# A change to a kernel

A Trainium2 kernel in raw Bass. Each change is traced through the code before it is run; then its result is given, and at the end why.

## The inputs

From the reference program:

~~~python
D_MODEL = 1024
BATCH = 1
SEQ = 256
DEPTH = 2
D_MIX = D_MODEL
D_FF = 2816
NSA_HEADS = 8
NSA_KV_GROUPS = 2
NSA_HEAD_DIM = 64
NSA_GROUP_SIZE = NSA_HEADS // NSA_KV_GROUPS
NSA_OUT = NSA_HEADS * NSA_HEAD_DIM
NSA_KV_DIM = NSA_KV_GROUPS * NSA_HEAD_DIM
CMP_BLOCK = 32
CMP_STRIDE = 16
SLC_BLOCK = 64
SLC_TOPK = 8
WINDOW = 512
Q_BLOCK = 128
POOL_WINDOWS = (2, 4, 8, 16)
POOL_GROUPS = 4
POOL_GROUP_DIM = 64
POOL_DIM = POOL_GROUPS * POOL_GROUP_DIM
GLA_HEADS = 4
GLA_KEY_DIM = 32
GLA_VAL_DIM = 64
GLA_GATE_RANK = 16
GLA_TAU = 16.0
GLA_CHUNK = 64
GLA_QK = GLA_HEADS * GLA_KEY_DIM
GLA_OUT = GLA_HEADS * GLA_VAL_DIM
IN_SPLITS = (NSA_OUT, NSA_KV_DIM, NSA_KV_DIM, NSA_KV_DIM, NSA_KV_DIM, NSA_KV_DIM, NSA_KV_DIM,
             3 * NSA_HEADS, POOL_DIM, GLA_QK, GLA_QK, GLA_OUT, GLA_GATE_RANK, GLA_OUT)
D_IN = NSA_OUT + 6 * NSA_KV_DIM + 3 * NSA_HEADS + POOL_DIM + 2 * GLA_QK + 2 * GLA_OUT + GLA_GATE_RANK
ALPHA = (2.0 * DEPTH) ** 0.25
LN_EPS = 1e-5
def setup_inputs(seed=0):
    out = dict(first_inputs(seed))
    for name, value in second_inputs(seed + 1).items():
        if name != "x":
            out[name + "_2"] = value
    return out
def setup_inputs(seed=0):
    import zlib
    import numpy as np
    out = dict(_drawn_inputs(seed))
    spreads = {}
    factors = {'gla_ba': 4.08, 'gla_norm_g': 3.192}
    for name, (base, spread) in spreads.items():
        noise = np.random.default_rng([zlib.crc32(name.encode()), seed]).standard_normal(out[name].shape)
        drawn = base * np.exp(spread * noise) if base else spread * noise
        out[name] = __import__('jax').numpy.asarray(drawn.astype(out[name].dtype))
    for name, factor in factors.items():
        out[name] = (out[name] * factor).astype(out[name].dtype)
    return out
~~~

## The kernel

This version passes the check below. Parts that the changes do not touch are left out, as marked.

~~~python
from contextlib import ExitStack
import math
import concourse.bass as bass
from concourse import mybir
F32 = mybir.dt.float32
F32R = mybir.dt.float32r
ALU = mybir.AluOpType
ACT = mybir.ActivationFunctionType
AX = mybir.AxisListType
P = 128
D = 1024
KT = D // P
SEQ = 256
TT = SEQ // P
# ... lines 15 to 28 left out
NSA_Q, NSA_KC, NSA_VC, NSA_KS, NSA_VS, NSA_KW, NSA_VW = 0, 512, 640, 768, 896, 1024, 1152
# ... lines 30 to 34 left out
        self.sem, self.per = ctx.enter_context(nc.semaphore(name)), per
# ... lines 36 to 38 left out
class Chain:
    def __init__(self, eng, sem):
        self.eng, self.sem, self.n = eng, sem, 0
    def mark(self, ins):
        self.n += 1
        ins.then_inc(self.sem, 1)
        return self.n
    def wait(self, n=None):
        self.eng.wait_ge(self.sem, self.n if n is None else n)
    def link(self, ins):
        self.mark(ins)
        self.wait()
# ... lines 51 to 89 left out
def weight_plan(w):
    plan, start = [], {}
    for l in range(DEPTH):
        for j in range(2):
            if j == 1:
                start["mix", l] = len(plan)
                wi = w["w_in"][l]
                heads = lambda f0: [(NSA_Q + f0, 64), (NSA_Q + f0 + 256, 64), (NSA_Q + f0 + 64, 64), (NSA_Q + f0 + 320, 64)]
                twice = lambda c0: [(c0, 64), (c0, 64), (c0 + 64, 64), (c0 + 64, 64)]
                for pieces in ([(NSA_VS, P), (NSA_VW, P)], [(POOL_U, 256)], [(GLA_K, P), (NSA_GATE, 24), (GLA_A, 16)], [(GLA_Q, 256)],
                               twice(NSA_KC), twice(NSA_VC), [(NSA_KS, P), (NSA_KW, P)], heads(0), heads(128), [(GLA_V, 256)],
# ... lines 101 to 134 left out
for _name, _n in (("ident", P), ("upto", P), ("after", P), ("causal", 3 * P), ("cmp_mask", 2 * N_CMP), ("has_cmp", 2)):
# ... lines 136 to 138 left out
def shape_constants():
# ... lines 140 to 146 left out
    put("ident", s == t)
# ... lines 148 to 150 left out
    put("causal", np.concatenate([tri, np.zeros((P, P)), tri], 1))
# ... lines 152 to 162 left out
    row, col = np.arange(P)[:, None] % CHUNK, np.arange(CHUNK)[None, :]
# ... lines 164 to 167 left out
    heads = ((np.arange(P) // 32)[:, None] == (np.arange(256) // 64)[None, :])
# ... lines 169 to 172 left out
    return {
# ... lines 174 to 176 left out
        "const_heads": heads.astype(np.float32),
# ... lines 178 to 181 left out
def two_block_model(nc, w, out):
# ... lines 183 to 190 left out
    def sb(name, shape, dt=F32):
# ... lines 192 to 211 left out
    ps = ctx.enter_context(nc.psum_tensor("ps", [P, 8, 512], F32))
    c_at = {name: slice(a, b) for name, (a, b) in CONST_AT.items()}
    ident = consts[:, c_at["ident"]]
# ... lines 215 to 309 left out
    def features_product(pe, n, bank, tiles=2, xpass=None, between=None):
# ... lines 311 to 327 left out
    def gates_turned(pe, src, bank, c):
        for t in range(TT):
            last = nc.tensor.transpose(ps[:, bank, c + 16 * t:c + 16 * t + 16], src[:, t * P:(t + 1) * P], ident[0:16, 0:16])
        return last
    def tokens_part(pe, n, bank, t, half, width=CW):
# ... lines 333 to 337 left out
    def tokens_product(pe, n, bank, width=CW, between=None):
# ... lines 339 to 352 left out
    def open_stage(pe, n, edge):
        src, xpass = edge["src"], edge["xpass"]
        turned_set = lambda e: pe.wait_ge(aT_lo_set.sem, aT_lo_set.count(xpass, e))
        if not edge["early"]:
            turn_tile(pe, edge, 0, 1 if edge.get("begun") else 0)
# ... lines 358 to 439 left out
    def turn_hidden(pe, hid, s, bank):
        pe.wait_ge(hid_made, hid + 1)
        h = hidden_buffer(s).rearrange("p (t c) -> p t c", t=TT)
        for ft in range(2):
            for t in range(TT):
                last = nc.tensor.transpose(ps[:, bank, ft * SEQ + t * P:ft * SEQ + (t + 1) * P], h[:, t, ft * P:(ft + 1) * P], ident)
# ... lines 446 to 557 left out
    def turn_bank(pe, src, t, half, scaled=False):
        for q in range(4):
# ... lines 560 to 563 left out
            else:
                last = nc.tensor.transpose(o, tile, ident)
# ... lines 566 to 594 left out
    def norm_vector(dve, q, scale, xpass, n_last, pre):
        ch = Chain(dve, dve_chain)
        ch.n = dve_steps[0]
        def summed_up(t, a):
            c = slice(512 * a, 512 * a + 512)
            wait_y(dve, q, 2 * t + a, n_last)
            ch.link(nc.vector.scalar_tensor_tensor(out=Z[:, t, c], in0=ps[:, 2 * t + a, :], scalar=scale / ALPHA, in1=x[:, t, c],
                                                   op0=ALU.mult, op1=ALU.add))
        def spread(t, a):
            ch.mark(nc.vector.bn_stats(stats[:, t, a, :], Z[:, t, 512 * a:512 * a + 512]))
        def normed(t):
            ch.wait()
            ch.link(nc.vector.bn_aggr(mv[:, t, :], stats[:, t, :, :].rearrange("p a b -> p (a b)")))
# ... lines 608 to 613 left out
            for c in halves:
                ch.mark(nc.vector.scalar_tensor_tensor(out=Z[:, t, c], in0=Z[:, t, c], scalar=mv[:, t, 0:1], in1=gb[:, 0, c],
# ... lines 616 to 661 left out
    def norm_pool(pool, q):
# ... lines 663 to 670 left out
        pool.dma_start(gb[:, 0, :], w["ln_g"][l, j:j + 1, :].to_broadcast([P, D])).then_inc(gain_landed, 16)
        pool.dma_start(gb[:, 1, :], w["ln_b"][l, j:j + 1, :].to_broadcast([P, D])).then_inc(gain_landed, 16)
# ... lines 673 to 753 left out
    scored = signal("nsa_scored", 8)
# ... lines 755 to 760 left out
    HEADS = [f + 4 * g for f in range(4) for g in range(2)]
    def mix_loads(pool, l):
# ... lines 763 to 780 left out
        load(gla_g, w["gla_norm_g"][l:l + 1, :].to_broadcast([P, 256]))
# ... lines 782 to 785 left out
    def mix_tensor(pe, l, edge):
# ... lines 787 to 797 left out
        def decay_input():
            by_dve(0)
            for t in range(TT):
                last = nc.tensor.transpose(ps[0:16, 3, t * P:(t + 1) * P], gka[:, t, 152:168], ident)
# ... lines 802 to 819 left out
                last = nc.tensor.matmul(ps[:, 3, SEQ + t * P:SEQ + (t + 1) * P], consts[:, c_at["after"]], la[:, s],
                                        start=True, stop=True)
# ... lines 822 to 863 left out
        def gla_output_turned():
            pe.wait_ge(gla_o.sem, gla_o.count(l, 0))
            for f in range(2):
                for t in range(TT):
                    last = nc.tensor.transpose(ps[:, 7, f * SEQ + t * P:f * SEQ + (t + 1) * P],
                                               o_gla[:, t * 256 + f * P:t * 256 + (f + 1) * P], ident)
            last.then_inc(gla_turned.sem, 1)
        def scores(f):
            if f:
                pe.wait_ge(peaked.sem, peaked.count(l, 2 * f - 1))
            for k, (keys, more) in enumerate(((k_sel, N_CMP), (k_win, 0))):
                for t in range(TT):
                    for g in range(2):
# ... lines 877 to 879 left out
                        if k and t:
                            last.then_inc(scored.sem, 1)
        def turned_over(e):
            E = probs(e)
# ... lines 884 to 886 left out
            for b in range(2):
                for q in range(3):
                    nc.tensor.transpose(ps[:, 4 + b, q * P:(q + 1) * P], E[:, 384 * b + q * P:384 * b + (q + 1) * P], ident)
                last = nc.tensor.transpose(ps[0:N_CMP, 4 + b, 384:512], E[:, 768 + N_CMP * b:768 + N_CMP * (b + 1)], ident)
# ... lines 891 to 908 left out
        pair = lambda t, r: t[:, 2 * r:2 * r + 2, :].rearrange("p k s -> p (k s)")
        def rows(r, k, t):
            if t == 0:
                pe.wait_ge(mixT_lo.sem, mixT_lo.count(l, r))
            rows_tile(pe, n1 + r, pair(aT_hi, k), pair(aT_lo, k), t, first=r == 0)
# ... lines 914 to 966 left out
        last_rows(pe, [(n1 + 2, pair(aT_hi, 3), pair(aT_lo, 3), lambda: pe.wait_ge(mixT_lo.sem, mixT_lo.count(l, 2))),
                       (n1 + 3, pair(aT_hi, 1), pair(aT_lo, 1), lambda: pe.wait_ge(mixT_lo.sem, mixT_lo.count(l, 3)))], 3 * l + 1, 3 * l + 1)
# ... lines 969 to 972 left out
    def mix_scalar(act, l):
        n0, n1 = start["mix", l], start["mix_out", l]
        ch = Chain(act, act_chain)
        ch.n = act_steps[0]
        def projected(u):
            act.wait_ge(weights_used, n0 + u + 1)
        def exps(e):
            E, st = probs(e), stat[:, e % 2, :]
            act.wait_ge(peaked.sem, peaked.count(l, e))
            for k, s in enumerate(PART):
                last = nc.scalar.activation(E[:, s], E[:, s], ACT.Exp, bias=st[:, 6 + k:7 + k], scale=0.125,
# ... lines 984 to 1005 left out
        nc.scalar.activation(tanh_g, gka[:, :, 128:152], ACT.Tanh, scale=0.5).then_inc(gate_tanh.sem, 1)
# ... lines 1007 to 1010 left out
        ch.link(nc.scalar.activation(absz, ps[:, 4, 0:SEQ], ACT.Abs))
        ch.link(nc.scalar.activation(absz, absz, ACT.Exp, scale=-1.0))
# ... lines 1013 to 1015 left out
        nc.scalar.activation(E1, ps[:, 3, 0:SEQ], ACT.Exp, scale=1.0 / 16).then_inc(b_exp.sem, 1)
        nc.scalar.activation(E2, ps[:, 3, 0:SEQ], ACT.Exp, scale=-1.0 / 16).then_inc(b_exp.sem, 1)
        nc.scalar.activation(E3, ps[:, 3, SEQ:512], ACT.Exp, scale=1.0 / 16).then_inc(b_exp.sem, 1)
# ... lines 1019 to 1066 left out
    def mix_vector(dve, l):
        n0, n1 = start["mix", l], start["mix_out", l]
        ch = Chain(dve, dve_chain)
        ch.n = dve_steps[0]
        causal, cmpm = consts[:, c_at["causal"]], consts[:, c_at["cmp_mask"]]
        def projected(u):
            dve.wait_ge(weights_used, n0 + u + 1)
        def compress_blocks(v):
            for r in range(2):
                rows = slice(64 * r, 64 * r + 64)
                nc.vector.tensor_tensor(
                    blocks[rows, v, :, :].rearrange("p j (g n) -> p j g n", g=2), window_view(ps[rows, 1 + v, :], r),
                    cmp_pe[rows, v, :].unsqueeze(2).unsqueeze(3).to_broadcast([64, 16, 2, N_CMP]), ALU.add).then_inc(mix_dve.sem, 1)
# ... lines 1080 to 1086 left out
        def head_gates():
            dve.wait_ge(gate_tanh.sem, gate_tanh.count(l, 0))
            tg = tanh_g.rearrange("p t (h b) -> p h b t", b=3)
            for k, b in enumerate((1, 2, 0)):
                m = ch.mark(nc.vector.tensor_scalar(gate[:, :, k, :], tg[:, :, b, :], 0.5, 0.5, ALU.mult, ALU.add))
            ch.wait(m)
            ch.mark(nc.vector.tensor_tensor(gate[:, :, 2, :], gate[:, :, 2, :],
                                            consts[:, c_at["has_cmp"]].unsqueeze(1).to_broadcast([P, 8, 2]), ALU.mult))
        def decayed_queries_keys():
# ... lines 1096 to 1103 left out
            for t in range(TT):
                last = nc.vector.tensor_tensor(
                    q_heads[:, t, :].rearrange("p (h s) -> p h s", h=4),
                    qtT[:, t * P:(t + 1) * P].unsqueeze(1).to_broadcast([P, 4, P]),
                    head_mask.rearrange("p (h v) -> p h v", h=4)[:, :, 0:1].to_broadcast([P, 4, P]), ALU.mult)
            last.then_inc(qk_set.sem, 1)
        def gla_scores():
            for t in range(TT):
                dve.wait_ge(at_done.sem, at_done.count(l, t))
                nc.vector.tensor_tensor(att[:, t, :].rearrange("p (h s) -> p h s", h=4),
                                        ps[:, 6 + t, :].rearrange("p (h s) -> p h s", h=4),
                                        consts[:, c_at["upto"]].unsqueeze(1).to_broadcast([P, 4, P]),
# ... lines 1116 to 1131 left out
        def gla_squares():
            dve.wait_ge(gla_sq.sem, gla_sq.count(l, 0))
            ch.link(nc.vector.tensor_reduce(ss_gla, sq.rearrange("p (h v) -> p h v", v=64), AX.X, ALU.add))
            nc.vector.tensor_scalar(ss_gla, ss_gla, 1.0 / 64, RMS_EPS, ALU.mult, ALU.add).then_inc(gla_ss.sem, 1)
            ch.link(nc.vector.tensor_tensor(o_gla.rearrange("p (t c) -> p t c", t=2), ps[:, 7, :].rearrange("p (t c) -> p t c", t=2),
                                            gla_g.unsqueeze(1).to_broadcast([P, 2, 256]), ALU.mult))
        def gla_output():
            dve.wait_ge(mix_act.sem, mix_act.count(l, 6))
            ch.link(nc.vector.tensor_tensor(o_gla, o_gla, gr, ALU.mult))
            dve.wait_ge(gla_rs.sem, gla_rs.count(l, 0))
            oh = o_gla.rearrange("p (h v) -> p h v", v=64)
            nc.vector.tensor_tensor(oh, oh, rs_gla.unsqueeze(2).to_broadcast([P, 8, 64]), ALU.mult).then_inc(gla_o.sem, 1)
# ... lines 1144 to 1147 left out
        def peaks(e):
            E, st = probs(e), stat[:, e % 2, :]
            b0 = 2 * (e % 2)
            dve.wait_ge(scored.sem, scored.count(l, e))
# ... lines 1152 to 1157 left out
            mask = [causal[:, 0:P], causal[:, P:384]] * 2 + [cmpm[:, 0:N_CMP], cmpm[:, N_CMP:2 * N_CMP]]
            for k in range(6):
                m = ch.mark(nc.vector.tensor_tensor_reduce(out=E[:, PART[k]], in0=src[k], in1=mask[k], scale=1.0,
# ... lines 1161 to 1164 left out
        def weights(e):
            E, st, h = probs(e), stat[:, e % 2, :], HEADS[e]
            dve.wait_ge(exped.sem, exped.count(l, e))
            ch.link(nc.vector.reciprocal(st[:, 18:24], st[:, 12:18]))
            ch.link(nc.vector.tensor_tensor(st[:, 18:24], st[:, 18:24], gate[:, h, :, :].rearrange("p b t -> p (b t)"), ALU.mult))
            for k, s in enumerate(PART):
                last = nc.vector.tensor_scalar(E[:, s], E[:, s], st[:, 18 + k:19 + k], None, ALU.mult)
                if k < 5:
                    ch.mark(last)
# ... lines 1174 to 1261 left out
    def x_squares(act, q, t):
        if t == 0:
            wait_x(act, q, 0)
            nc.scalar.activation(junk[:, 0, :], x[:, 0, :], ACT.Square, scale=1.0 / ROOT_D, accum_out=ss2[:, 0:1]).then_inc(pre_sq.sem, 1)
            return
        for half in range(2):
# ... lines 1268 to 1272 left out
            nc.scalar.activation(junk[:, 1, c], x[:, 1, c], ACT.Square, scale=1.0 / ROOT_D,
                                 accum_out=(ss_half, ss2[:, 1:2])[half]).then_inc(pre_sq.sem, 1)
    def mlp_squares(act, q, t):
        wait_x(act, q, t)
        nc.scalar.activation(junk[:, t, :], x[:, t, :], ACT.Square, scale=1.0 / ROOT_D, accum_out=ss2[:, t:t + 1]).then_inc(mlp_sq.sem, 1)
# ... lines 1278 to 1291 left out
    def token_factors(dve, q, t=0):
        dve.wait_ge(pre_rs.sem, pre_rs.count(q // 2, t))
        nc.vector.tensor_scalar(diag[t], ident, rs2[:, t:t + 1], None, ALU.mult).then_inc(pre_done.sem, 1)
# ... lines 1295 to 1297 left out
    def load_pre_gain(pool, q):
# ... lines 1299 to 1302 left out
        pool.dma_start(pre_g, w["norm_g_2"][q // 2, 2 * (q % 2):2 * (q % 2) + 1, :].to_broadcast([P, D])).then_inc(pre_gain.sem, 16)
# ... lines 1304 to 1342 left out
    def addnorm_vector(dve, a, xpass, n_last):
        ch = Chain(dve, dve_chain)
        ch.n = dve_steps[0]
        following = xpass is not None
        dve.wait_ge(add_gain.sem, 16 * (a + 1))
        def weighted_y(t, half):
# ... lines 1349 to 1355 left out
            ch.mark(nc.vector.scalar_tensor_tensor(out=Z[:, t, c], in0=ps[:, b, :], scalar=ROOT_D, in1=gb[:, 1, c],
# ... lines 1357 to 1363 left out
        def added_weighted(t):
# ... lines 1365 to 1367 left out
            for half in range(2):
# ... lines 1369 to 1377 left out
                else:
                    ch.link(last)
# ... lines 1380 to 1423 left out
    def addnorm_pool(pool, a):
# ... lines 1425 to 1427 left out
        pool.dma_start(gb[:, 1, :], w["norm_g_2"][a // 2, 1 + 2 * (a % 2):2 + 2 * (a % 2), :].to_broadcast([P, D])).then_inc(add_gain.sem, 16)
# ... lines 1429 to 1438 left out
    HN = 8
# ... lines 1440 to 1458 left out
    def head_squares_vector(dve, i, ch, g, factor, scale=None):
        part, squares, product = output_group(i, g)
        ss = head_ss(i, g)
        ch.mark(nc.vector.tensor_tensor(product, part, factor, ALU.mult))
        dve.wait_ge(out_sq, squares_count(i, g))
        ch.link(nc.vector.tensor_reduce(ss.rearrange("p (t h) -> p t h", t=part.shape[1]), squares, AX.X, ALU.add))
        if scale is not None:
            ch.link(nc.vector.tensor_tensor(ss, ss, scale, ALU.mult))
        nc.vector.tensor_scalar(ss, ss, 1.0 / P, RMS_EPS, ALU.mult, ALU.add).then_inc(out_ss, 1)
    def head_norm_vector(dve, i, ch, g):
# ... lines 1469 to 1471 left out
        nc.vector.tensor_tensor(part, product, rs.unsqueeze(3).to_broadcast(list(part.shape)), ALU.mult).then_inc(out_set, 1)
# ... lines 1473 to 1476 left out
    def pair_turned_tensor(pe, i, j, bank, xpass):
        pe.wait_ge(out_set, group_count(i, j))
        for a in range(2):
            for t in range(TT):
                last = nc.tensor.transpose(ps[:, bank, a * SEQ + t * P:a * SEQ + (t + 1) * P], M4[:, t, 2 * j + a, :], ident)
# ... lines 1482 to 1513 left out
    def mixer_tensor(pe, i, xpass_out, edge):
        (gdn_tensor, mlstm_tensor, diff_tensor)[i % 3](pe, i, xpass_out, edge)
    def mixer_scalar(act, i, xpass_out):
        ch = Chain(act, act_chain)
        ch.n = act_steps[0]
        (gdn_scalar, mlstm_scalar, diff_scalar)[i % 3](act, i, ch, xpass_out)
        act_steps[0] = ch.n
    def mixer_vector(dve, i, xpass_out):
        ch = Chain(dve, dve_chain)
        ch.n = dve_steps[0]
        (gdn_vector, mlstm_vector, diff_vector)[i % 3](dve, i, ch, xpass_out)
        dve_steps[0] = ch.n
    qT4 = cols(0, 0, 1024).rearrange("p (f s) -> p f s", s=SEQ)
    kT4 = cols(0, 1024, 2048).rearrange("p (f s) -> p f s", s=SEQ)
    v8 = ws[4].rearrange("p (t c) -> p t c", c=D)
    og = ws[5].rearrange("p (t c) -> p t c", c=D)
    tri = param[:, 0:P]
    gate_b = param[:, P:P + 16]
    ml_gain = ws[3][:, 0:D]
    raw_g = small[:, 272:304].rearrange("p (t c) -> p t c", c=16)
    lnf = small[:, 304:320].rearrange("p (t h) -> p t h", h=HN)
    absf = small[:, 320:336].rearrange("p (t h) -> p t h", h=HN)
    Bsum = small[:, 336:352].rearrange("p (t h) -> p t h", h=HN)
    cgate = small[:, 352:368].rearrange("p (t h) -> p t h", h=HN)
    ml_st = small[:, 368:432].rearrange("p (r c) -> p r c", c=16)
    ml_gT = ws[6][0:16, 0:SEQ]
    ml_gates = signal("mlstm_gates_copied", 1)
    ml_gates_turned = signal("mlstm_gates_turned", 1)
    ml_pre = signal("mlstm_gate_biased", 1)
    ml_tanh = signal("mlstm_gate_tanh", 1)
    ml_cap = signal("mlstm_gate_capped", 1)
    ml_ln = signal("mlstm_log_set", 1)
    ml_lf = signal("mlstm_log_forget", 1)
    ml_B = signal("mlstm_running_sum", 1)
    ml_c = signal("mlstm_key_bias", 1)
    ml_act = signal("mlstm_projected", len(ML_ORDER) - 1)
    taken = signal("values_taken", HN)
    def mlstm_parameters(load, i):
        load(tri, w["const_tri"])
        load(gate_b, w["mlstm_gate_b_2"].rearrange("n a h -> n (a h)").to_broadcast([P, 16]))
        load(ml_gain, w["mlstm_norm_g_2"].to_broadcast([P, D]))
    def running_sums(pe, i):
        wait_params(pe, i)
        pe.wait_ge(ml_lf.sem, 1)
        for t in range(TT):
            o = ps[:, 2, HN * t:HN * (t + 1)]
            if t:
                nc.tensor.matmul(o, tri[:, P - 1:P].to_broadcast([P, P]), lnf[:, 0, :], start=True, stop=False)
            last = nc.tensor.matmul(o, tri, lnf[:, t, :], start=(t == 0), stop=True)
        last.then_inc(ml_B.sem, 1)
    ML_SCORES = {5: 0, 6: 1, 7: 2, 8: 3, 9: 4, 10: 5, 11: 6, 12: 7}
    ML_TURN = {u + 2: h for u, h in ML_SCORES.items()}
# ... lines 1566 to 1571 stand in the diff
        else:
            eng.wait_ge(ml_act.sem, ml_act.count(0, u - (u > 2)))
# ... lines 1574 to 1599 stand in the diff
            for h in ML_VALUES.get(u, ())[:1]:
                weighted_values(pe, h, 0)
            if u in ML_TURNED:
                j, bank = ML_TURNED[u]
                if j == 1:
                    pe.wait_ge(peaked.sem, peaked.count(2, HN - 1))
                if j == 2:
                    pe.wait_ge(weighed.sem, weighed.count(2, HN - 1))
                pair_turned_tensor(pe, i, j, bank, xpass)
            for h in ML_VALUES.get(u, ())[1:]:
                weighted_values(pe, h, 0)
        open_stage(pe, n0, edge)
        for u, (kind, j) in list(enumerate(ML_ORDER))[2:]:
            ml_projected(pe, u - 2)
            if kind == "g":
                gates_product(pe, n0 + u, u % 2)
            elif kind in "qk":
                features_product(pe, n0 + u, u % 2, between=gates if u == 3 else None)
            else:
                tokens_product(pe, n0 + u, u % 2)
            after(u)
        ml_projected(pe, 11)
        ml_projected(pe, 12)
        for r in range(4):
            pair_rows(pe, i, r, xpass)
            if r < 3:
                after(13 + r)
    def weights_over(pe, h, turn):
        E = head_probs(h)
        pe.wait_ge(weighed.sem, weighed.count(DEPTH + turn, h))
        if h:
            pe.wait_ge(pT_act.sem, pT_act.count(DEPTH + turn, h - 1))
        for q in range(3):
            last = nc.tensor.transpose(ps[:, 6, q * P:(q + 1) * P], E[:, q * P:(q + 1) * P], ident)
        last.then_inc(p_turned.sem, 1)
    def values_half(h):
        return ps[:, 7, SEQ * (h % 2):SEQ * (h % 2) + SEQ]
    def weighted_values(pe, h, turn):
        T, o = head_turned(h), values_half(h)
        pe.wait_ge(pT_act.sem, pT_act.count(DEPTH + turn, h))
        if h:
            pe.wait_ge(taken.sem, taken.count(turn, h - 1))
        v = slice(h * P, (h + 1) * P)
        nc.tensor.matmul(o[:, 0:P], T[:, 0:P], v8[:, 0, v], start=True, stop=True)
        nc.tensor.matmul(o[:, P:SEQ], T[:, P:SEQ], v8[:, 0, v], start=True, stop=False)
        nc.tensor.matmul(o[:, P:SEQ], T[:, SEQ:384], v8[:, 1, v], start=False, stop=True).then_inc(summed.sem, 1)
    def head_probs(h):
        return cols(6, 1024 * (h % 2), 1024 * (h % 2) + 768)
    def head_turned(h):
        return cols(7, 512 * (h % 2), 512 * (h % 2) + 384)
    def mlstm_scalar(act, i, ch, xpass):
        n0 = start["in", i]
        def projected(u, kind, j):
            act.wait_ge(weights_used, n0 + u + 1)
            b = u % 2
            if kind in "qk":
                c = 512 * j + (1024 if kind == "k" else 0)
                nc.scalar.copy(cols(0, c, c + 512), ps[:, b, :]).then_inc(ml_act.sem, 1)
            elif kind == "v":
                nc.scalar.copy(v8[:, :, CW * j:CW * (j + 1)], ps[:, b, :].rearrange("p (t c) -> p t c", t=TT)).then_inc(ml_act.sem, 1)
            else:
                nc.scalar.activation(og[:, :, CW * j:CW * (j + 1)], ps[:, b, :].rearrange("p (t c) -> p t c", t=TT), ACT.Tanh,
                                     scale=0.5).then_inc(ml_act.sem, 1)
        def exps(h):
            st, E = ml_st[:, h % 4, :], cols(6, 1024 * (h % 2) + 512, 1024 * (h % 2) + 896)
            act.wait_ge(peaked.sem, peaked.count(2, h))
            nc.scalar.activation(E[:, 0:P], E[:, 0:P], ACT.Exp, bias=st[:, 2:3])
            nc.scalar.activation(E[:, P:384], E[:, P:384], ACT.Exp, bias=st[:, 3:4])
            nc.scalar.activation(st[:, 4:6], st[:, 4:6], ACT.Exp).then_inc(exped.sem, 1)
        for u in range(16):
            if u < 13 and u != 2:
                projected(u, *ML_ORDER[u])
            if u == 2:
                act.wait_ge(weights_used, n0 + 3)
                nc.scalar.copy(ml_gT, ps[0:16, 0, 0:SEQ]).then_inc(ml_gates.sem, 1)
            if u == 3:
                act.wait_ge(ml_pre.sem, 1)
                nc.scalar.activation(raw_g[:], raw_g[:], ACT.Tanh, scale=1.0 / 15).then_inc(ml_tanh.sem, 1)
            if u == 3:
                act.wait_ge(ml_cap.sem, 1)
                ch.link(nc.scalar.activation(absf[:], raw_g[:, :, 8:16], ACT.Abs))
                ch.link(nc.scalar.activation(absf[:], absf[:], ACT.Exp, scale=-1.0))
                nc.scalar.activation(absf[:], absf[:], ACT.Ln, bias=1.0).then_inc(ml_ln.sem, 1)
            if u in ML_TURN:
                h = ML_TURN[u]
                act.wait_ge(p_turned.sem, p_turned.count(2, h))
                if h >= 2:
                    act.wait_ge(summed.sem, summed.count(2, h - 2))
                nc.scalar.copy(head_turned(h), ps[:, 6, 0:384]).then_inc(pT_act.sem, 1)
            if u in ML_TURNED:
                pair_turned_scalar(act, *ML_TURNED[u], xpass)
            if u in ML_SCORES:
                exps(ML_SCORES[u])
            if u in ML_PAIR:
                act.wait_ge(taken.sem, taken.count(0, 2 * ML_PAIR[u] + 1))
                head_norm_scalar(act, i, ML_PAIR[u])
            if u:
                split_high(act, n0 + u + 3)
    def mlstm_vector(dve, i, ch, xpass):
        n0 = start["in", i]
        wait_params(dve, i)
        causal = consts[:, c_at["causal"]]
        def peaks(h):
# ... lines 1703 to 1711 stand in the diff
        def weights(h):
            st, b = ml_st[:, h % 4, :], h % 2
            E, Pw = cols(6, 1024 * b + 512, 1024 * b + 896), head_probs(h)
# ... lines 1715 to 1723 stand in the diff
                                                   op0=ALU.mult, op1=ALU.max))
            ch.link(nc.vector.tensor_tensor(st[:, 8:10], st[:, 8:10], st[:, 4:6], ALU.max))
            ch.link(nc.vector.reciprocal(st[:, 10:12], st[:, 8:10]))
        def scaled(h):
            st, o = ml_st[:, h % 4, :], values_half(h)
            dve.wait_ge(summed.sem, summed.count(2, h))
            ch.mark(nc.vector.tensor_scalar(M4[:, 0, h, :], o[:, 0:P], st[:, 10:11], None, ALU.mult))
            nc.vector.tensor_scalar(M4[:, 1, h, :], o[:, P:SEQ], st[:, 11:12], None, ALU.mult).then_inc(taken.sem, 1)
        def pair_gate(j):
            c = slice(CW * j, CW * (j + 1))
            ml_projected(dve, ML_ORDER.index(("o", j)))
            ch.link(nc.vector.tensor_scalar(og[:, :, c], og[:, :, c], 0.5, 0.5, ALU.mult, ALU.add))
            ch.mark(nc.vector.tensor_tensor(og[:, :, c], og[:, :, c], ml_gain[:, c].unsqueeze(1).to_broadcast([P, TT, CW]), ALU.mult))
        for u in range(16):
            if u - 1 in ML_PAIR:
                head_norm_vector(dve, i, ch, ML_PAIR[u - 1])
            if u in ML_SCORES:
                peaks(ML_SCORES[u])
            for h in ML_VALUES.get(u, ())[:1]:
                scaled(h)
            if u in ML_TURNED:
                pair_turned_vector(dve, *ML_TURNED[u], xpass)
            for h in ML_VALUES.get(u, ())[1:]:
                scaled(h)
            if u in ML_SCORES:
                weights(ML_SCORES[u])
            if u in ML_PAIR:
                j = ML_PAIR[u]
                dve.wait_ge(taken.sem, taken.count(0, 2 * j + 1))
                head_squares_vector(dve, i, ch, j, og.rearrange("p t (h v) -> p t h v", v=P)[:, :, 2 * j:2 * j + 2, :])
            if u == 3:
                dve.wait_ge(ml_gates_turned.sem, 1)
                nc.vector.tensor_tensor(raw_g[:], ps[:, 3, 0:32].rearrange("p (t c) -> p t c", t=TT),
                                        gate_b.unsqueeze(1).to_broadcast([P, TT, 16]), ALU.add).then_inc(ml_pre.sem, 1)
                dve.wait_ge(ml_tanh.sem, 1)
                nc.vector.tensor_scalar(raw_g[:], raw_g[:], 15.0, None, ALU.mult).then_inc(ml_cap.sem, 1)
            if u == 3:
                dve.wait_ge(ml_ln.sem, 1)
                dve.wait_ge(ml_cap.sem, 1)
                nc.vector.scalar_tensor_tensor(out=lnf[:], in0=raw_g[:, :, 8:16], scalar=0.0, in1=absf[:], op0=ALU.min,
                                               op1=ALU.subtract).then_inc(ml_lf.sem, 1)
            if u == 4:
                dve.wait_ge(ml_B.sem, 1)
                ch.link(nc.vector.tensor_copy(Bsum[:], ps[:, 2, 0:16].rearrange("p (t h) -> p t h", h=HN)))
                nc.vector.tensor_tensor(cgate[:], raw_g[:, :, 0:8], ps[:, 2, 0:16].rearrange("p (t h) -> p t h", h=HN),
                                        ALU.subtract).then_inc(ml_c.sem, 1)
            if u < 13 and ML_ORDER[u][0] == "o":
                pair_gate(ML_ORDER[u][1])
            if u:
                split_low(dve, n0 + u + 3)
    qk_tok = ws[1].rearrange("p (b t v c) -> p b t v c", b=2, t=TT, v=2)
    qT8 = ws[0].rearrange("p (f s) -> p f s", s=SEQ)
    kT8 = ws[2].rearrange("p (f s) -> p f s", s=SEQ)
    rope = param[:, 0:2 * ROT].rearrange("p (t a c) -> p t a c", t=TT, a=2)
    lam_p = param[:, 32:288]
    df_gain = param[:, 288:416]
    chunk_mask = param[:, 416:800]
    rt = ws[8][:, 0:512].rearrange("p (k t h c) -> p k t h c", k=4, t=TT, c=8)
    df_st = small[:, 400:480].rearrange("p (r c) -> p r c", c=40)
    lam = small[:, 480:488]
    LAMBDA_INIT = 0.8 - 0.6 * math.exp(-0.3 * 2)
    df_act = signal("diff_projected_by_act", 12)
    df_rot = signal("diff_rotated", 4)
    df_turned = signal("diff_qk_turned", 8)
    df_tcopy = signal("diff_qk_turned_copied", 8)
    df_lam = signal("diff_lambda_sums", 1)
    df_lexp = signal("diff_lambda_exps", 1)
    def diff_parameters(load, i):
        load(param[:, 0:2 * ROT], w["const_rope"])
        load(lam_p, w["diff_lambda_2"].rearrange("n a d -> n (a d)").to_broadcast([P, 256]))
        load(chunk_mask, w["const_chunks"])
        load(df_gain, w["diff_norm_g_2"].to_broadcast([P, P]))
    DF_SCORES = {3: 0, 4: 1, 5: 2, 6: 3, 8: 4, 9: 5, 11: 6, 12: 7}
    DF_TURN = {5: 0, 6: 1, 7: 2, 8: 3, 10: 4, 11: 5, 12: 6, 13: 7}
    DF_VALUES = {6: (0,), 7: (1,), 8: (2,), 9: (3,), 11: (4,), 12: (5,), 13: (6, 7)}
    DF_PAIR = {u: hs[-1] // 2 for u, hs in DF_VALUES.items() if hs[-1] % 2}
    DF_QK = {2: 0, 4: 1, 7: 2, 10: 3}
    DF_TURNED = {9: (0, 2), 11: (1, 2), 13: (2, 4), 14: (3, 5)}
    def diff_tensor(pe, i, xpass, edge):
        n0 = start["in", i]
        def scores(h):
            if h % 2 == 0:
# ... lines 1806 to 1815 stand in the diff
            if j:
                pe.wait_ge(df_tcopy.sem, df_tcopy.count(0, 2 * j - 1))
            if j == 3:
                pe.wait_ge(aT_lo_set.sem, aT_lo_set.count(xpass, 0))
            for v in range(2):
                for a in range(2):
                    for t in range(TT):
                        last = nc.tensor.transpose(ps[:, 2 + v, a * SEQ + t * P:a * SEQ + (t + 1) * P],
                                                   qk_tok[:, j % 2, t, v, a * P:(a + 1) * P], ident)
                last.then_inc(df_turned.sem, 1)
        def after(u):
            if u in DF_TURNED:
                j, bank = DF_TURNED[u]
                if j == 0:
                    pe.wait_ge(df_tcopy.sem, df_tcopy.count(0, 5))
                if j == 1:
                    pe.wait_ge(df_tcopy.sem, df_tcopy.count(0, 7))
                if j == 2:
                    pe.wait_ge(peaked.sem, peaked.count(3, HN - 1))
                if j < 2:
                    pair_turned_tensor(pe, i, j, bank, xpass)
            if u in DF_SCORES:
                scores(DF_SCORES[u])
            if u in DF_TURN:
                weights_over(pe, DF_TURN[u], 1)
            for h in DF_VALUES.get(u, ())[:1]:
                weighted_values(pe, h, 1)
            if u in (13, 14):
                pair_turned_tensor(pe, i, *DF_TURNED[u], xpass)
            for h in DF_VALUES.get(u, ())[1:]:
                weighted_values(pe, h, 1)
            if u in DF_QK:
                queries_keys(DF_QK[u])
        open_stage(pe, n0, edge)
        for u in range(2, 12):
            pe.wait_ge(df_act.sem, df_act.count(0, u - 2))
            tokens_product(pe, n0 + u, u % 2)
            after(u)
        pe.wait_ge(df_act.sem, df_act.count(0, 11))
        pe.wait_ge(aT_lo_set.sem, aT_lo_set.count(xpass, 1))
        for r in range(4):
            pair_rows(pe, i, r, xpass)
            if r < 3:
                after(12 + r)
    def diff_scalar(act, i, ch, xpass):
        n0 = start["in", i]
        def projected(u, kind, j):
            act.wait_ge(weights_used, n0 + u + 1)
            dst = v8[:, :, CW * j:CW * (j + 1)] if kind == "v" else qk_tok[:, j % 2, :, "qk".index(kind), :]
            nc.scalar.copy(dst, ps[:, u % 2, :].rearrange("p (t c) -> p t c", t=TT)).then_inc(df_act.sem, 1)
        def exps(h):
            st, E = df_st[:, h % 2, :], head_probs(h)
            act.wait_ge(peaked.sem, peaked.count(3, h))
            for k, s in enumerate(DIFF_PART):
                last = nc.scalar.activation(E[:, s], E[:, s], ACT.Exp, bias=st[:, 4 + k:5 + k], scale=0.125,
# ... lines 1871 to 1877 left out
        for u in range(15):
# ... lines 1879 to 1888 left out
            for h in DF_VALUES.get(u, ())[:1]:
# ... lines 1890 to 1892 left out
            for h in DF_VALUES.get(u, ())[1:]:
                values_copied(h)
            if u in DF_QK:
                for v in range(2):
                    j = DF_QK[u]
                    act.wait_ge(df_turned.sem, df_turned.count(0, 2 * j + v))
                    nc.scalar.copy((qT8, kT8)[v][:, 2 * j:2 * j + 2, :],
# ... lines 1900 to 1908 left out
    def diff_vector(dve, i, ch, xpass):
        n0 = start["in", i]
        wait_params(dve, i)
        ch.link(nc.vector.tensor_tensor_reduce(out=rt[:, 0, :, :, :].rearrange("p t h c -> p (t h c)")[:, 0:64], in0=lam_p[:, 0:64],
                                               in1=lam_p[:, 64:128], scale=1.0, scalar=0.0, op0=ALU.mult, op1=ALU.add,
                                               accum_out=lam[:, 0:1]))
        nc.vector.tensor_tensor_reduce(out=rt[:, 1, :, :, :].rearrange("p t h c -> p (t h c)")[:, 0:64], in0=lam_p[:, 128:192],
                                       in1=lam_p[:, 192:256], scale=1.0, scalar=0.0, op0=ALU.mult, op1=ALU.add,
                                       accum_out=lam[:, 1:2]).then_inc(df_lam.sem, 1)
        def rotate(j):
            tok = qk_tok[:, j % 2].rearrange("p t v (h c) -> p t (v h) c", c=64)
            x1, x2 = tok[:, :, :, 0:8], tok[:, :, :, 8:16]
            cs = [rope[:, :, a, :].unsqueeze(2).to_broadcast([P, TT, 8, 8]) for a in range(2)]
            for k, (a, b) in enumerate(((x1, cs[0]), (x2, cs[1]), (x1, cs[1]), (x2, cs[0]))):
                ch.mark(nc.vector.tensor_tensor(rt[:, k], a, b, ALU.mult))
            ch.wait()
            ch.mark(nc.vector.tensor_tensor(x1, rt[:, 0], rt[:, 1], ALU.subtract))
            nc.vector.tensor_tensor(x2, rt[:, 2], rt[:, 3], ALU.add).then_inc(df_rot.sem, 1)
        def peaks(h):
            E, st = head_probs(h), df_st[:, h % 2, :]
            dve.wait_ge(scored.sem, scored.count(3, h))
            if h >= 2:
                dve.wait_ge(p_turned.sem, p_turned.count(3, h - 2))
            for k, s in enumerate(DIFF_PART):
                c = (slice(0, P), slice(P, 384))[k % 2]
                ch.mark(nc.vector.tensor_tensor_reduce(out=E[:, s], in0=ps[:, 4 + k // 2, c], in1=chunk_mask[:, c], scale=1.0,
# ... lines 1935 to 1937 left out
        def weights(h):
            E, st = head_probs(h), df_st[:, h % 2, :]
            dve.wait_ge(exped.sem, exped.count(3, h))
            ch.link(nc.vector.reciprocal(st[:, 12:16], st[:, 8:12]))
            ch.link(nc.vector.tensor_scalar(st[:, 14:16], st[:, 14:16], lam[:, 5:6], None, ALU.mult))
            for t in range(TT):
                ch.mark(nc.vector.tensor_scalar(E[:, DIFF_PART[2 + t]], E[:, DIFF_PART[2 + t]], st[:, 14 + t:15 + t], None, ALU.mult))
            ch.wait()
            for t in range(TT):
                last = nc.vector.scalar_tensor_tensor(out=E[:, DIFF_PART[t]], in0=E[:, DIFF_PART[t]], scalar=st[:, 12 + t:13 + t],
                                                      in1=E[:, DIFF_PART[2 + t]], op0=ALU.mult, op1=ALU.add)
                if t == 0:
                    ch.mark(last)
            last.then_inc(weighed.sem, 1)
        ch.link(nc.vector.tensor_scalar(df_gain, df_gain, 1.0 - LAMBDA_INIT, None, ALU.mult))
        dve.wait_ge(df_lexp.sem, 1)
        ch.link(nc.vector.tensor_tensor(lam[:, 4:5], lam[:, 3:4], lam[:, 2:3], ALU.subtract))
        ch.link(nc.vector.tensor_scalar(lam[:, 5:6], lam[:, 4:5], LAMBDA_INIT, None, ALU.subtract))
        for u in range(15):
# ... lines 1957 to 1967 left out
            if u in DF_PAIR:
                j = DF_PAIR[u]
                dve.wait_ge(taken.sem, taken.count(1, 2 * j + 1))
                head_squares_vector(dve, i, ch, j, df_gain.unsqueeze(1).unsqueeze(1).to_broadcast([P, TT, 2, P]))
# ... lines 1972 to 2030 left out
    def gdn_parameters(load, i):
# ... lines 2032 to 2034 left out
        load(g_gain, w["gdn_norm_g_2"][j:j + 1, :].to_broadcast([P, P]))
        load(a_log, w["gdn_a_log_2"][j:j + 1, :].to_broadcast([P, HN]))
        load(dt_b, w["gdn_dt_bias_2"][j:j + 1, :].to_broadcast([P, HN]))
    def gdn_pool(pool, i):
        j = i // 3
        wait_params(pool, i)
        def gained(c):
            pool.wait_ge(gd_z.sem, gd_z.count(j, c))
            z = g_z[:, :, 2 * c:2 * c + 2, :]
            nc.gpsimd.tensor_tensor(z, z, g_gain.unsqueeze(1).unsqueeze(1).to_broadcast([P, TT, 2, P]), ALU.mult).then_inc(gd_zg.sem, 1)
# ... lines 2045 to 2051 left out
        for t in range(TT):
            pool.wait_ge(gd_kbe.sem, gd_kbe.count(j, t))
            pool.wait_ge(gd_rk.sem, gd_rk.count(j, 0))
            nc.gpsimd.tensor_tensor(g_k[:, t, :, :], g_k[:, t, :, :], g_rkes[:, t, :].unsqueeze(2).to_broadcast([P, HN, P]),
# ... lines 2056 to 2071 left out
    def gdn_tensor(pe, i, xpass, edge):
        j, n0 = i // 3, start["in", i]
        done = lambda s, k=0: pe.wait_ge(s.sem, s.count(j, k))
        upto, after = consts[:, c_at["upto"]], consts[:, c_at["after"]]
# ... lines 2076 to 2081 left out
        def sums():
            done(gd_g, 1)
            done(gd_ga, 1)
            for t in range(TT):
                nc.tensor.matmul(ps[:, 3, 8 * t:8 * t + 8], upto, g_g[:, t, :], start=True, stop=True)
                nc.tensor.matmul(ps[:, 3, 16 + 8 * t:24 + 8 * t], after, g_g[:, t, :], start=True, stop=True)
                for c in range(2):
                    e = 32 + 8 * (2 * t + c)
                    last = nc.tensor.matmul(ps[:, 3, e:e + 8], upto[:, 64 * c + 63:64 * c + 64].to_broadcast([P, P]),
                                            g_g[:, t, :], start=True, stop=True)
            last.then_inc(gd_sums.sem, 1)
            for u, (t, hh) in enumerate(TH):
                for q in range(4):
                    h = 4 * hh + q
                    last = nc.tensor.matmul(ps[:, 4 + u, q * P:(q + 1) * P], g_g[:, t, h:h + 1].to_broadcast([P, P]), upto,
# ... lines 2097 to 2112 left out
        def turned_chunk(bank, src):
            for t in range(TT):
                for a in range(2):
                    last = nc.tensor.transpose(ps[:, bank, (2 * t + a) * P:(2 * t + a + 1) * P], src[:, a, t * P:(t + 1) * P], ident)
# ... lines 2117 to 2252 left out
        nc.tensor.transpose(ps[:, 2, 0:96], conv_rows, ident[0:96, 0:96]).then_inc(gd_cwT.sem, 1)
# ... lines 2254 to 2321 left out
    def gdn_scalar(act, i, ch, xpass):
# ... lines 2323 to 2327 left out
        def first_tap(e, bank):
# ... lines 2329 to 2334 left out
            for a in range(2):
                f = conv_at(e, a)
                last = nc.scalar.activation(conv_dst(e)[:, a, :], ps[:, bank, a * SEQ:(a + 1) * SEQ], ACT.Copy, scale=conv_w[:, 3, f:f + 1])
# ... lines 2338 to 2367 left out
        def state_decayed(c):
            for hh in range(2):
# ... lines 2370 to 2372 left out
                for h in range(4 * hh, 4 * hh + 4):
                    last = nc.scalar.activation(g_S[:, (c + 1) % 2, h, :], g_S[:, c % 2, h, :], ACT.Copy, scale=g_el[:, c, h:h + 1])
# ... lines 2375 to 2381 left out
        for u in range(17):
# ... lines 2383 to 2387 left out
            if u == 2:
                nc.scalar.copy(g_ab, ps[0:16, 3, 0:SEQ]).then_inc(gd_ga.sem, 1)
                done(gd_g, 0)
                nc.scalar.activation(g_beta[:], gate_in[:, :, 8:16], ACT.Tanh, scale=0.5).then_inc(gd_ga.sem, 1)
                ch.link(nc.scalar.activation(g_ea, a_log, ACT.Exp))
                ch.link(nc.scalar.activation(g_ln[:], g_g[:], ACT.Abs))
                ch.link(nc.scalar.activation(g_ln[:], g_ln[:], ACT.Exp, scale=-1.0))
# ... lines 2395 to 2464 left out
    def gdn_vector(dve, i, ch, xpass):
        j, n0 = i // 3, start["in", i]
        done = lambda s, k=0: dve.wait_ge(s.sem, s.count(j, k))
        each = lambda s, n=P, width=P: s.unsqueeze(2).to_broadcast([n, s.shape[1], width])
        mask = lambda m: m.unsqueeze(1).to_broadcast([P, HN, CHUNK])
# ... lines 2470 to 2473 left out
        def convolved(e, bank):
            done(gd_tap0, e)
            for s in range(1, 4):
                for a in range(2):
# ... lines 2478 to 2480 left out
                    if not (s == 3 and a == 1):
                        ch.mark(last)
# ... lines 2483 to 2489 left out
        def differences():
            done(gd_sexp, 2)
            ch.link(nc.vector.tensor_copy(g_gc[:], ps[:, 3, 0:16].rearrange("p (t h) -> p t h", h=HN)))
# ... lines 2493 to 2502 left out
        def key_factors():
            done(gd_r, 0)
            ch.link(nc.vector.tensor_tensor(g_brk[:], g_beta[:], rk, ALU.mult))
            ch.mark(nc.vector.tensor_tensor(g_bre[:], g_brk[:], g_eg[:], ALU.mult))
# ... lines 2507 to 2509 left out
            for t in range(TT):
                done(gd_dexp, t)
                decayed.append(ch.mark(nc.vector.tensor_tensor(g_dec[:, t, :, :], g_dec[:, t, :, :], each(rk[:, t, :], width=CHUNK),
                                                               ALU.mult)))
        def first_level():
            m = []
            for t in range(TT):
                done(gd_kk, t)
                ch.wait(decayed[t])
                m.append(ch.mark(nc.vector.tensor_tensor(g_A[:, t, :, :], blocks(4 + t), g_dec[:, t, :, :], ALU.mult)))
            for t in range(TT):
                done(gd_brow, t)
                ch.wait(m[t])
                m.append(ch.mark(nc.vector.tensor_tensor(g_A[:, t, :, :], g_A[:, t, :, :], blocks(6 + t), ALU.mult)))
            for t in range(TT):
                ch.wait(m[TT + t])
                m.append(ch.mark(nc.vector.tensor_tensor(g_A[:, t, :, :], mask(id64), g_A[:, t, :, :], ALU.subtract)))
# ... lines 2527 to 2529 left out
            for r, o in (CK, CK[::-1]):
                last = nc.vector.tensor_tensor(g_TT[o, 1, :, :], g_A[r, 1, :, :],
                                               level0T[r, :].unsqueeze(1).to_broadcast([CHUNK, HN, CHUNK]), ALU.mult)
# ... lines 2533 to 2542 left out
        def v_scaled(c):
            done(gd_tn, 4 + c)
            nc.vector.tensor_tensor(g_v[:, :, 2 * c:2 * c + 2, :], ps[:, 3, :].rearrange("p (t a v) -> p t a v", t=TT, v=P),
                                    g_beta[:, :, 2 * c:2 * c + 2].unsqueeze(3).to_broadcast([P, TT, 2, P]), ALU.mult).then_inc(gd_vc.sem, 1)
# ... lines 2547 to 2553 left out
        def query_factors():
            done(gd_r, 1)
            ch.link(nc.vector.tensor_scalar(rq, rq, float(P) ** -0.5, None, ALU.mult))
# ... lines 2557 to 2569 left out
        def output_taken(t):
            for hh in range(2):
                dve.wait_ge(out_sq, squares_count(i, 2 * t + hh))
                hs = heads_of(hh)
                taken.append(ch.mark(nc.vector.tensor_tensor(g_prod[t][:, hs, :], four(6 * t + hh), g_z[:, t, hs, :], ALU.mult)))
        def head_sums(t):
# ... lines 2576 to 2578 left out
            ch.link(nc.vector.tensor_tensor(ss, ss, g_rq2[:, t, :], ALU.mult))
# ... lines 2580 to 2589 left out
        nc.vector.tensor_tensor(g_g[:], gate_in[:, :, 0:8], dt_b.unsqueeze(1).to_broadcast([P, TT, HN]), ALU.add).then_inc(gd_g.sem, 1)
        done(gd_ga, 2)
        ch.link(nc.vector.scalar_tensor_tensor(out=g_g[:], in0=g_g[:], scalar=0.0, in1=g_ln[:], op0=ALU.max, op1=ALU.add))
        nc.vector.scalar_tensor_tensor(out=g_g[:], in0=g_g[:], scalar=-1.0, in1=g_ea.unsqueeze(1).to_broadcast([P, TT, HN]),
                                       op0=ALU.mult, op1=ALU.mult).then_inc(gd_g.sem, 1)
        done(gd_ga, 1)
        ch.link(nc.vector.tensor_scalar(g_beta[:], g_beta[:], 0.5, 0.5, ALU.mult, ALU.add))
# ... lines 2597 to 2688 left out
    def _(sp):
        sp.dma_start(x[:, 0, :], w["x"][0, 0:P, :]).then_inc(x_landed[0], 16)
        sp.dma_start(ident, w["const_main"][:, c_at["ident"]]).then_inc(ident_landed, 16)
# ... lines 2692 to 2756 left out
    def _(dve):
# ... lines 2758 to 2767 left out
        for st in ST:
            if st[0] == "ffn":
                ffn_vector(dve, st[1], st[2])
            elif st[0] == "norm":
                _, q, scale, xpass, n_last, pre = st
                norm_vector(dve, q, scale, xpass, n_last, pre)
# ... lines 2774 to 2816 left out
~~~

## The check

Each version is built for the chip and then run in the instruction-level simulator with its race detector on. The run must end, and the outputs must be finite and agree with the reference within bounds. A version can fail by a data race, a semaphore race, a deadlock, NaN or inf, wrong values, a read of memory that it has not written, or a refusal by the build. The simulator fills memory that was never written with NaN and refuses most reads of bytes that still belong to an earlier tile.

## Change 1, to the kernel above

~~~diff
--- before.py
+++ after.py
@@ -1566,6 +1566,7 @@
     ML_VALUES = {u + 3: (h,) for u, h in ML_SCORES.items() if h < 6} | {14: (6, 7)}
     ML_PAIR = {u: hs[-1] // 2 for u, hs in ML_VALUES.items() if hs[-1] % 2}
     ML_TURNED = {11: (0, 2), 13: (1, 5), 14: (2, 4), 15: (3, 5)}
+    score_bank = lambda h: 3 if h in (1, 3, 5) else 4
     def ml_projected(eng, u):
         if ML_ORDER[u][0] == "g":
             eng.wait_ge(ml_gates.sem, 1)
@@ -1574,26 +1575,30 @@
     def mlstm_tensor(pe, i, xpass, edge):
         n0 = start["in", i]
         def scores(h):
-            r = slice(64 * (h % 2), 64 * (h % 2) + 64)
             if h == 0:
                 pe.wait_ge(ml_c.sem, 1)
             if h in (0, 4):
                 ml_projected(pe, ML_ORDER.index(("k", h // 4)))
             if h:
                 pe.wait_ge(weighed.sem, weighed.count(2, h - 1))
-            nc.tensor.matmul(ps[:, 4, 0:P], qT4[r, h // 2, 0:P], kT4[r, h // 2, 0:P], start=True, stop=True)
-            nc.tensor.matmul(ps[:, 4, P:384], qT4[r, h // 2, P:SEQ], kT4[r, h // 2, :], start=True, stop=True)
-            for t in range(TT):
-                last = nc.tensor.matmul(ps[:, 5, t * P:(t + 1) * P], cgate[:, t, h:h + 1].to_broadcast([P, P]),
-                                        ident, start=True, stop=True)
-            last.then_inc(scored.sem, 1)
+            heads = (h, h + 1) if h < 6 else (h,)
+            pair = tuple((slice(64 * (e % 2), 64 * (e % 2) + 64), score_bank(e)) for e in heads)
+            for r, b in pair:
+                nc.tensor.matmul(ps[:, b, 0:P], qT4[r, h // 2, 0:P], kT4[r, h // 2, 0:P], start=True, stop=True)
+            for r, b in pair:
+                nc.tensor.matmul(ps[:, b, P:384], qT4[r, h // 2, P:SEQ], kT4[r, h // 2, :], start=True, stop=True)
+            for e in heads:
+                for t in range(TT):
+                    c = SEQ * (e % 2) + t * P
+                    last = nc.tensor.matmul(ps[:, 5, c:c + P], cgate[:, t, e:e + 1].to_broadcast([P, P]), ident, start=True, stop=True)
+            last.then_inc(scored.sem, len(heads))
         def gates():
             pe.wait_ge(ml_gates.sem, 1)
             gates_turned(pe, ml_gT, 3, 0).then_inc(ml_gates_turned.sem, 1)
         def after(u):
             if u == 4:
                 running_sums(pe, i)
-            if u in ML_SCORES:
+            if ML_SCORES.get(u) in (0, 2, 4, 6, 7):
                 scores(ML_SCORES[u])
             if u in ML_TURN:
                 weights_over(pe, ML_TURN[u], 0)
@@ -1703,9 +1708,9 @@
             st, b = ml_st[:, h % 4, :], h % 2
             E = cols(6, 1024 * b + 512, 1024 * b + 896)
             dve.wait_ge(scored.sem, scored.count(2, h))
-            ch.mark(nc.vector.tensor_tensor_reduce(out=E[:, 0:P], in0=ps[:, 5, 0:P], in1=causal[:, 0:P], scale=1.0,
+            ch.mark(nc.vector.tensor_tensor_reduce(out=E[:, 0:P], in0=ps[:, 5, SEQ * b:SEQ * b + P], in1=causal[:, 0:P], scale=1.0,
                                                    scalar=-3.0e38, op0=ALU.add, op1=ALU.max, accum_out=st[:, 0:1]))
-            ch.link(nc.vector.tensor_tensor_reduce(out=E[:, P:384], in0=ps[:, 5, 0:SEQ], in1=causal[:, P:384], scale=1.0,
+            ch.link(nc.vector.tensor_tensor_reduce(out=E[:, P:384], in0=ps[:, 5, SEQ * b:SEQ * b + SEQ], in1=causal[:, P:384], scale=1.0,
                                                    scalar=-3.0e38, op0=ALU.add, op1=ALU.max, accum_out=st[:, 1:2]))
             ch.link(nc.vector.tensor_scalar(st[:, 2:4], st[:, 0:2], 0.0, -1.0, ALU.max, ALU.mult))
             nc.vector.tensor_tensor(st[:, 4:6], st[:, 2:4], Bsum[:, :, h], ALU.subtract).then_inc(peaked.sem, 1)
@@ -1715,9 +1720,9 @@
             dve.wait_ge(exped.sem, exped.count(2, h))
             if h >= 2:
                 dve.wait_ge(p_turned.sem, p_turned.count(2, h - 2))
-            ch.mark(nc.vector.tensor_tensor_reduce(out=Pw[:, 0:P], in0=ps[:, 4, 0:P], in1=E[:, 0:P], scale=0.125, scalar=0.0,
+            ch.mark(nc.vector.tensor_tensor_reduce(out=Pw[:, 0:P], in0=ps[:, score_bank(h), 0:P], in1=E[:, 0:P], scale=0.125, scalar=0.0,
                                                    op0=ALU.mult, op1=ALU.add, accum_out=st[:, 6:7]))
-            nc.vector.tensor_tensor_reduce(out=Pw[:, P:384], in0=ps[:, 4, P:384], in1=E[:, P:384], scale=0.125, scalar=0.0,
+            nc.vector.tensor_tensor_reduce(out=Pw[:, P:384], in0=ps[:, score_bank(h), P:384], in1=E[:, P:384], scale=0.125, scalar=0.0,
                                            op0=ALU.mult, op1=ALU.add, accum_out=st[:, 7:8]).then_inc(weighed.sem, 1)
             dve.wait_ge(weighed.sem, weighed.count(2, h))
             ch.link(nc.vector.scalar_tensor_tensor(out=st[:, 8:10], in0=st[:, 6:8], scalar=-1.0, in1=st[:, 6:8],
@@ -1806,10 +1811,10 @@
                 pe.wait_ge(df_tcopy.sem, df_tcopy.count(0, h + 1))
             if h:
                 pe.wait_ge(peaked.sem, peaked.count(3, h - 1))
-            for c in range(2):
-                r = slice(64 * c, 64 * c + 64)
-                nc.tensor.matmul(ps[:, 4 + c, 0:P], qT8[r, h, 0:P], kT8[r, h, 0:P], start=True, stop=True)
-                last = nc.tensor.matmul(ps[:, 4 + c, P:384], qT8[r, h, P:SEQ], kT8[r, h, :], start=True, stop=True)
+            for q, k, o in ((slice(0, P), slice(0, P), slice(0, P)), (slice(P, SEQ), slice(0, SEQ), slice(P, 384))):
+                for c in range(2):
+                    r = slice(64 * c, 64 * c + 64)
+                    last = nc.tensor.matmul(ps[:, 4 + c, o], qT8[r, h, q], kT8[r, h, k], start=True, stop=True)
             last.then_inc(scored.sem, 1)
         def queries_keys(j):
             pe.wait_ge(df_rot.sem, df_rot.count(0, j))
~~~

### Trace

1. Hunks in order.
 - `score_bank`: a new lambda, giving bank 3 for heads 1, 3, 5 and bank 4 for 0, 2, 4, 6, 7.
 - `scores(h)`: heads h and h+1 together for h < 6. It writes banks 3 and 4 (columns 0:384) and bank 5 at `SEQ * (e % 2) + t * P`, and adds `len(heads)` to `scored`.
 - `after`: calls `scores` only for 0, 2, 4, 6, 7.
 - `peaks`: reads bank 5 at `SEQ*b`.
 - `weights`: reads `score_bank(h)`.
 - diff `scores`: loop order changes, banks 4 and 5.

2. Coverage of heads. `ML_SCORES` maps u=5..12 to h=0..7. The calls are u=5 (heads 0, 1), u=7 (2, 3), u=9 (4, 5), u=11 (6), u=12 (7). `ML_SCORES.get(u)` gives None elsewhere, which is not in the tuple. Every head is computed once.

3. Operands. For h=0, `pair` is (0:64, bank 4), (64:128, bank 3), and `h // 2` is 0 for both heads. For h=4 the tile is 2 for heads 4 and 5. Head 7 gives rows 64:128, bank 4. The old code used `64 * (h % 2)` and `h // 2`, so head 1 read tile 0, rows 64:128, as now. Feature copies go 512 columns at a time, two tiles of 256. The wait on `("k", h // 4)` at h=0 covers tiles 0 and 1 (heads 0 to 3), and at h=4 it covers tiles 2 and 3 (heads 4 to 7). Is head 5's key read too early? It is read inside `scores(4)`, after that wait. The q order relative to k in `ML_ORDER` is left out, but heads h and h+1 share one q tile, so the odd head needs nothing more than the even one.

4. Semaphore values. `signal("nsa_scored", 8)` with pass 2 suggests a base of 16; its count method is left out. `scores(0)` takes 16 to 18, `scores(2)` to 20, `scores(4)` to 22, head 6 to 23, head 7 to 24. `peaks(0)` needs 17, `peaks(1)` 18, `peaks(7)` 24. All are met by the matmul group that wrote that head's data. Could a later group satisfy an earlier wait wrongly? `scores(2)` first waits for `weighed.count(2, 1)`, which lies behind `peaks(1)`, so no. The total is still 8, so pass 3 starts where it did. The Trainium skill's overview says compute semaphores increment by 1, so an increment of 2 on a matmul is the odd form here. `then_inc` takes a value, and nothing printed refuses 2. That leaves a small doubt about the build.

5. Is the increment a completion signal for all eight matmuls? The Trainium skill's TensorE page says MATMULs start and complete in program order, even across tiles, so the one increment on the last matmul covers both heads.

6. Row tiles. The new order puts rows 0:64 and rows 64:128 next to each other, and these can run together. The PSUM page warns that two row tiles writing one bank × quadrant at once collide. Here row tile 0 writes bank 4 and row tile 64 writes bank 3, in both loops. The following `cgate` matmuls use all 128 rows into bank 5. Heads 6 and 7 share bank 4 from different row tiles, but `scores(7)` waits for weighed of 6 between them. No pair meets. Every matmul is `start=True, stop=True`, so clearing a bank's bits leaves finished data in place.

7. Bank 3 before u=5. At u=3 `gates_turned(pe, ml_gT, 3, 0)` writes it and DVE reads `ps[:, 3, 0:32]`, incrementing `ml_pre`. Can head 1's scores overwrite that? `scores(0)` waits on `ml_c`. That increment follows `ml_tanh`, which ACT raised after `ml_pre`, so the read is done. Data from the preceding stage in bank 3 had to leave before the projections could use its turned result. The copy lines are left out.

8. Bank 3 in u=5..10. Projections use `u % 2`, banks 0 and 1; running sums use 2, turned probabilities 6, values 7. `ML_TURNED` uses 2, 5, 4, 5. None is bank 3. Head 1's bank is rewritten by `scores(2)` after weighed of 1; head 3's by `scores(4)` after weighed of 3. Head 5's last read ends with weighed of 5, for which `scores(6)` waits at u=11. `pair_rows` begins after u=12, so any bank it takes is safe from that read.

9. Bank 5. `scores(0)` fills 0:256 for head 0 and 256:512 for head 1. `peaks(0)` starts only at the joint increment, so PE is no longer writing the bank. `peaks(1)` with b=1 reads 256:384 and then 256:512, matching c=256 and 384. Head 6 reads 0:256, head 7 256:512. Before `scores(6)`, weighed of 5 lies behind `peaks(5)` on DVE; before `scores(7)`, weighed of 6 lies behind `peaks(6)`. The turn into bank 5 at u=13 waits for peaked of head 7, and the bank 4 turn at u=14 waits for weighed of 7.

10. Waits that vanished: `scores(1)`, `scores(3)` and `scores(5)` no longer hold PE for weighed of 0, 2, 4. Did SBUF reuse lean on them? `peaks(3)` writes E of parity 1, read before by `weights(1)`, which DVE itself ended with a wait on weighed of 1; ACT's `exps(1)` finished before exped of 1, awaited there too. Pw reuse is guarded by `p_turned.count(2, h - 2)`. `weights_over` has its own weighed wait. Nothing rested on the removed ones.

11. Deadlock. At u=7 PE needs weighed of 1, made at DVE u=6 from scored 18 (already raised at u=5) and exped of 1 (ACT u=6). `weights(3)` needs p_turned of 1, issued by PE at u=8, before `scores(4)` at u=9. DVE needs no score later than before. No cycle.

12. Diff hunk. First iteration: q 0:128, k 0:128, out 0:128, for c=0 and 1. Second: q 128:256, k 0:256, out 128:384. These are the same products into the same columns, with row tile 0 always in bank 4 and row tile 64 in bank 5. `last` is the final matmul issued.

13. Forecast. The riskiest new access is head 1's write into bank 3, closed by `pe.wait_ge(ml_c.sem, 1)`, with head 5's reuse closed by weighed of 5. The leftover doubts are the increment of 2 and the unprinted bank use of earlier stages. A pass is expected.

Verdict before the run: it passes the check (chance of passing: 88 in 100).

### Result

The version passed the check. It also gave the right result on a Trainium2 chip.

## Why change 1 passed

A near version failed with a data race:

~~~text
PsumBankConflict: PSUM bank conflict (core 0): DVE READ(ps) and the earlier PE WRITE(ps) both use PSUM bank 5, partitions 0-31, and nothing orders them: the earlier instruction is PE instruction #10274 and engine DVE is only synchronized with PE instructions through #10272.
Prior Instruction I-18162 :  PE Matmult out=[dt.float32@ps_set+2944:[[4096, 128], [1, 128]]] in=[dt.float32@consts_set:[[800, 128], [1, 128]], dt.float32@small_set+361:[[640, 128], [0, 128]]] start_tensor_calc=True stop_tensor_calc=True tile_size=(128, 128) tile_position=(0, 0)  update:S[nsa_scored]++1
[cut]
~~~

From that version to this one:

~~~diff
--- before.py
+++ after.py
@@ -1567,5 +1567,5 @@
     ML_PAIR = {u: hs[-1] // 2 for u, hs in ML_VALUES.items() if hs[-1] % 2}
     ML_TURNED = {11: (0, 2), 13: (1, 5), 14: (2, 4), 15: (3, 5)}
-    score_bank = lambda h: 4 - h % 2
+    score_bank = lambda h: 3 if h in (1, 3, 5) else 4
     def ml_projected(eng, u):
         if ML_ORDER[u][0] == "g":
@@ -1582,14 +1582,15 @@
             if h:
                 pe.wait_ge(weighed.sem, weighed.count(2, h - 1))
-            pair = tuple((slice(64 * a, 64 * a + 64), score_bank(a)) for a in range(2))
+            heads = (h, h + 1) if h < 6 else (h,)
+            pair = tuple((slice(64 * (e % 2), 64 * (e % 2) + 64), score_bank(e)) for e in heads)
             for r, b in pair:
                 nc.tensor.matmul(ps[:, b, 0:P], qT4[r, h // 2, 0:P], kT4[r, h // 2, 0:P], start=True, stop=True)
             for r, b in pair:
                 nc.tensor.matmul(ps[:, b, P:384], qT4[r, h // 2, P:SEQ], kT4[r, h // 2, :], start=True, stop=True)
-            for a in range(2):
+            for e in heads:
                 for t in range(TT):
-                    last = nc.tensor.matmul(ps[:, 5, a * SEQ + t * P:a * SEQ + (t + 1) * P],
-                                            cgate[:, t, h + a:h + a + 1].to_broadcast([P, P]), ident, start=True, stop=True)
-                last.then_inc(scored.sem, 1)
+                    c = SEQ * (e % 2) + t * P
+                    last = nc.tensor.matmul(ps[:, 5, c:c + P], cgate[:, t, e:e + 1].to_broadcast([P, P]), ident, start=True, stop=True)
+            last.then_inc(scored.sem, len(heads))
         def gates():
             pe.wait_ge(ml_gates.sem, 1)
@@ -1598,5 +1599,5 @@
             if u == 4:
                 running_sums(pe, i)
-            if u in ML_SCORES and ML_SCORES[u] % 2 == 0:
+            if ML_SCORES.get(u) in (0, 2, 4, 6, 7):
                 scores(ML_SCORES[u])
             if u in ML_TURN:
~~~

The easiest place to break is bank 5, which now holds two heads' bias rows. DVE's `peaks(h)` reads it as soon as `scored.count(2, h)` is met. In this version `last.then_inc(scored.sem, len(heads))` stands after the loop over both heads. So `peaks(0)` starts only when head 1's columns 256:512 are written too, since MATMULs complete in program order (the Trainium skill, TensorE page).

The near version had `last.then_inc(scored.sem, 1)` inside `for a in range(2)`. DVE was released after head 0's second matmul while PE still wrote head 1's part of the same bank. The message fits. Its write is at 2944 = 5*512 + 384 with `small_set+361` = 352 + 8 + 1, which is head 1's t = 1 matmul, #10274. DVE is synchronized only through #10272, which is head 0's last. The columns are disjoint, but the rule, from the message and the PSUM page, goes by bank and quadrant. The DVE read is likely `peaks(0)`.

The next group's write to bank 5 is held by `pe.wait_ge(weighed.sem, weighed.count(2, h - 1))`. The row tiles of a pair go to banks 4 and 3 through `score_bank`. Heads 6 and 7 are no longer paired; whether the near version also failed there was not run.

The trace in hindsight. Step 9 decided it: `peaks(0)` starts only at the joint increment, after head 1's matmuls into bank 5. Step 5 supports it with program-order completion, and step 6 closes the row tiles. Recounted: eight matmuls per pair and one `scored` increment of 2 per pair; the groups add 2, 2, 2, 1 and 1, which is 8 in all.

The result settles step 4's doubt about an increment of 2: build, simulator and chip accept it. It also settles the doubt about bank 3 in earlier stages, which step 7 left to unprinted copy lines. The base of 16 in step 4 rests on a left-out count method.

To carry over. When two heads' results are packed into disjoint columns of one PSUM bank and quadrant, and PE writes both without waiting for the reader in between, check that the semaphore that releases the reader rises only after the last of those matmuls, not after the reader's own columns.
